# A change to a kernel

A Trainium2 kernel in Tile. Each change is traced through the code before it is run; then its result is given, and at the end why.

## The inputs

From the reference program:

~~~python
D_MODEL = 1024
BATCH = 1
SEQ = 2048
DEPTH = 1
HEAD_DIM = 64
RWKV_HEADS = 8
RWKV_WIDTH = RWKV_HEADS * HEAD_DIM
DECAY_LORA = 32
AAA_LORA = 32
ATTN_HEADS = 8
ATTN_WIDTH = ATTN_HEADS * HEAD_DIM
MIX_WIDTH = RWKV_WIDTH + ATTN_WIDTH
Q_RANK = 256
KV_RANK = 128
IDX_HEADS = 4
IDX_DIM = 64
TOPK_MAX = 256
Q_BLOCK = 128
NORM_EPS = 1e-6
LN_EPS = 1e-5
GN_EPS = 64e-5
SHIFT_SIZES = [RWKV_WIDTH, RWKV_WIDTH, RWKV_WIDTH, DECAY_LORA, AAA_LORA]
SHIFT_COLS = sum(SHIFT_SIZES)
IN_SIZES = [SHIFT_COLS, RWKV_WIDTH, Q_RANK, KV_RANK, IDX_DIM, IDX_HEADS, ATTN_WIDTH]
IN_COLS = sum(IN_SIZES)
SHIFT_SPLITS = np.cumsum(SHIFT_SIZES)[:-1].tolist()
IN_SPLITS = np.cumsum(IN_SIZES)[:-1].tolist()
kernel_name = "hymba_rwkv7_dsa_hybrid"
_drawn_inputs = setup_inputs
def setup_inputs(seed: int = 0) -> dict:
    key = jax.random.key(seed)
    ks = jax.random.split(key, 24)
    L = DEPTH
    f32 = jnp.float32
    nrm = lambda k, shape, scale: scale * jax.random.normal(k, shape, f32)
    gain = lambda k, shape: 1.0 + 0.05 * jax.random.normal(k, shape, f32)
    hd = (L, RWKV_HEADS, HEAD_DIM)
    return {
        "x": nrm(ks[0], (BATCH, SEQ, D_MODEL), 1.0),
        "norm_g": gain(ks[1], (L, D_MODEL)),
        "w_in": nrm(ks[2], (L, D_MODEL, IN_COLS), D_MODEL ** -0.5),
        "mu_shift": jax.random.uniform(ks[3], (L, SHIFT_COLS), f32),
        "w0": jax.random.uniform(ks[4], (L, RWKV_WIDTH), f32, -2.0, 2.0),
        "w_up": nrm(ks[5], (L, DECAY_LORA, RWKV_WIDTH), 0.5 * DECAY_LORA ** -0.5),
        "a0": nrm(ks[6], (L, RWKV_WIDTH), 0.5),
        "a_up": nrm(ks[7], (L, AAA_LORA, RWKV_WIDTH), 0.5 * AAA_LORA ** -0.5),
        "k_k": 0.85 + 0.05 * jax.random.normal(ks[8], hd, f32),
        "k_a": gain(ks[9], hd),
        "r_k": nrm(ks[10], hd, 0.1),
        "gn_g": gain(ks[11], hd),
        "gn_b": nrm(ks[12], hd, 0.02),
        "q_norm_g": gain(ks[13], (L, Q_RANK)),
        "kv_norm_g": gain(ks[14], (L, KV_RANK)),
        "w_uq": nrm(ks[15], (L, Q_RANK, ATTN_WIDTH), Q_RANK ** -0.5),
        "w_uk": nrm(ks[16], (L, ATTN_HEADS, KV_RANK, HEAD_DIM), KV_RANK ** -0.5),
        "w_uv": nrm(ks[17], (L, ATTN_HEADS, KV_RANK, HEAD_DIM), KV_RANK ** -0.5),
        "w_qidx": nrm(ks[18], (L, Q_RANK, IDX_HEADS * IDX_DIM), Q_RANK ** -0.5),
        "kidx_g": gain(ks[19], (L, IDX_DIM)),
        "kidx_b": nrm(ks[20], (L, IDX_DIM), 0.02),
        "w_out": nrm(ks[21], (L, MIX_WIDTH, D_MODEL), MIX_WIDTH ** -0.5),
        "final_g": gain(ks[22], (D_MODEL,)),
    }
def setup_inputs(seed=0):
    import zlib
    import numpy as np
    out = dict(_drawn_inputs(seed))
    spreads = {}
    factors = {'k_k': 200.0,
     'gn_g': 9.408,
     'gn_b': 24.479,
     'q_norm_g': 6.994,
     'kv_norm_g': 8.0,
     'kidx_g': 7.665,
     'kidx_b': 8.0,
     'w_up': 2.828,
     'k_a': 2.845,
     'r_k': 2.78}
    for name, (base, spread) in spreads.items():
        noise = np.random.default_rng([zlib.crc32(name.encode()), seed]).standard_normal(out[name].shape)
        drawn = base * np.exp(spread * noise) if base else spread * noise
        out[name] = __import__('jax').numpy.asarray(drawn.astype(out[name].dtype))
    for name, factor in factors.items():
        out[name] = (out[name] * factor).astype(out[name].dtype)
    return out
~~~

## The kernel

This version passes the check below. Parts that the changes do not touch are left out, as marked.

~~~python
from contextlib import ExitStack, contextmanager
import concourse.bass as bass
import concourse.tile as tile
from concourse import mybir
from concourse._compat import with_exitstack
F32 = mybir.dt.float32
F32R = mybir.dt.float32r
BF16 = mybir.dt.bfloat16
I32 = mybir.dt.int32
U16 = mybir.dt.uint16
F16 = mybir.dt.float16
AF = mybir.ActivationFunctionType
OP = mybir.AluOpType
AX = mybir.AxisListType
PSUM = bass.MemoryType.PSUM
T = 2048
D = 1024
NB = 16
NG = 4
KD = 8
HD = 64
NP = 4
TOPK = 256.0
BIG = 2.0 ** 100
STEPS = 12
LOW = -3.0e38
DEC = 0.6065306597126334
C_R, C_K, C_V, C_WD, C_GR, C_QD, C_KV, C_KI, C_WI, C_GA = (
    0, 512, 1024, 1536, 1600, 2112, 2368, 2496, 2560, 2564)
@with_exitstack
def kernel_body(ctx: ExitStack, tc: tile.TileContext, x, norm_g, w_in, mu_shift, w0, w_up, a0, a_up,
# ... lines 32 to 34 left out
    V, S, G, PE = nc.vector, nc.scalar, nc.gpsimd, nc.tensor
    dma = nc.sync.dma_start
    uid = [0]
    def nm(s):
        uid[0] += 1
        return f"{s}_{uid[0]}"
    consts = ctx.enter_context(tc.tile_pool(name="consts", bufs=1))
    def const(shape, dt, name):
        return consts.tile(shape, dt, name=name, tag=name)
    def dram(shape, dt, name):
        return tc.dram_tile(shape, dt, name=name)
# ... lines 46 to 59 left out
    def on_act(b):
        return b % 2 == 0
# ... lines 62 to 77 left out
    def colvec(ap, n, name):
        t = const([128, n], F32, name)
        dma(t, ap.rearrange("(n p) -> p n", p=128))
        return t
    def vectors():
        mu_r = colvec(mu_shift[0, 0:1536], 12, "mu_r")
        om_r = const([128, 12], F32, "om_r")
        V.tensor_scalar(om_r, mu_r, -1.0, 1.0, op0=OP.mult, op1=OP.add)
        mu_w = const([128, 1], F32, "mu_w")
        for s in range(2):
            dma(mu_w[s * 64:(s + 1) * 64], mu_shift[0, 1536:1600].rearrange("(p o) -> p o", o=1))
        om_w = const([128, 1], F32, "om_w")
        V.tensor_scalar(om_w, mu_w, -1.0, 1.0, op0=OP.mult, op1=OP.add)
        w0c = colvec(w0[0], 4, "w0c")
        a0c = colvec(a0[0], 4, "a0c")
        kkc = colvec(k_k[0].rearrange("h d -> (h d)"), 4, "kkc")
        kac = colvec(k_a[0].rearrange("h d -> (h d)"), 4, "kac")
        oka = const([128, 4], F32, "oka")
        V.tensor_scalar(oka, kac, -1.0, 1.0, op0=OP.mult, op1=OP.add)
        qgc = colvec(q_norm_g[0], 2, "qgc")
        kvgc = colvec(kv_norm_g[0], 1, "kvgc")
        kig = const([128, 1], F32, "kig")
        kib = const([128, 1], F32, "kib")
        for s in range(2):
            dma(kig[s * 64:(s + 1) * 64], kidx_g[0].rearrange("(p o) -> p o", o=1))
            dma(kib[s * 64:(s + 1) * 64], kidx_b[0].rearrange("(p o) -> p o", o=1))
        rkc = colvec(r_k[0].rearrange("h d -> (h d)"), 4, "rkc")
        gng = colvec(gn_g[0].rearrange("h d -> (h d)"), 4, "gng")
        gnb = colvec(gn_b[0].rearrange("h d -> (h d)"), 4, "gnb")
        return dict(mu_r=mu_r, om_r=om_r, mu_w=mu_w, om_w=om_w, w0c=w0c, a0c=a0c, kkc=kkc, kac=kac, oka=oka, qgc=qgc, kvgc=kvgc, kig=kig, kib=kib, rkc=rkc, gng=gng, gnb=gnb)
    def rpow(out_ap, in_ap):
        G.tensor_tensor(out_ap, in_ap, mhalf[:in_ap.shape[0], :in_ap.shape[-1]], op=OP.pow)
    def f32(ap):
        return ap.bitcast(F32)
    @contextmanager
    def later(n=1):
        old = tc.cur_priority
        tc.cur_priority = old + n * 1000000
        yield
        tc.cur_priority = old
    def pools(stack, name, side):
        return (stack.enter_context(tc.tile_pool(name=name, bufs=1, side=side, reuse_waits="tile")),
                stack.enter_context(tc.tile_pool(name=name + "p", bufs=1, side=side, space=PSUM, reuse_waits="tile")))
    with ExitStack() as left, ExitStack() as right:
        env = dict(locals())
        with ExitStack() as sl:
            env["ps_"], env["pss"] = pools(sl, "pS", "left")
            with ExitStack() as sr:
                env["pa"], env["ps"] = pools(sr, "pX", "right")
                phase_as(env)
# ... lines 128 to 131 left out
        env["pa"], env["ps"] = pools(left, "pT", "left")
        with later(2):
            behind = phase_t(env)
        env["pa"], env["ps"] = pools(right, "pW", "right")
        V.tensor_reduce(any_bad, bad, axis=AX.X, op=OP.max)
        rows = env["ps"].tile([128, 512], F32, name="rows", tag="po", bufs=3)
        PE.matmul(rows[0:1, 0:1], any_bad, ones1, start=True, stop=True)
        V.tensor_scalar(flag, rows[0:1, 0:1], 0.5, None, op0=OP.is_gt)
        with later(3):
            phase_w(env, behind)
    redo = nc.values_load(flag, min_val=0, max_val=1)
    with tc.If(redo > 0):
        again(env)
    if dbg:
        for n in dbg:
            v = locals().get(n)
            for i, t in enumerate(v if isinstance(v, list) else [v]):
                if t is None:
                    continue
                if t.dtype == F32R:
                    t = f32(t)
                o = nc.dram_tensor(f"dbg_{n}_{i}", list(t.shape), t.dtype, kind="ExternalOutput").ap()
                dma(o, t)
class NS:
    def __init__(self, d):
        self.__dict__.update(d)
def picker(e, tls, KI, wi_a, wi_s, fast, spare=None):
# ... lines 159 to 179 left out
    def queries(j):
# ... lines 181 to 187 left out
        for hp in range(2):
            pq = e.pss.tile([128, 2, 256], F32, name=nm("lg"), tag="lg", bufs=2)
# ... lines 190 to 200 left out
    def scores(b, qh, ql):
# ... lines 202 to 204 left out
        for c0 in range(0, n, 512):
            w = min(512, n - c0)
            wp = max(w, 256)
            for h in range(4):
                lg = e.pss.tile([128, 512], F32, name=nm("lg"), tag="lg", bufs=2)
# ... lines 210 to 224 left out
    def setup_fast():
        for i in range(STEPS + 1):
            V.memset(halves[:, i:i + 1], 0.5 ** (i + 1))
        V.memset(powers[:, 0:1], -1.0)
        V.memset(powers[:, 1:3], -2.0 / 3.0)
        for i in range(8):
            V.memset(iota8[:, i:i + 1], i + 1.0)
    def quick(b, xs, on_act):
        n = (b + 1) * 128
        TE = G if on_act else V
# ... lines 235 to 243 left out
        def col(i, w=1):
            return st[:, i:i + w]
# ... lines 246 to 301 left out
    def exact(b, xs, on_act):
# ... lines 303 to 316 left out
        def col(i):
            return st[:, i:i + 1]
# ... lines 319 to 335 left out
        def rejected(cnt0, thr, res):
            c = st[:, cnt0:cnt0 + 16]
            if on_act:
                V.tensor_scalar(c, c, float(n), 0.5, op0=OP.add, op1=OP.mult)
            V.scalar_tensor_tensor(c, c, thr, c, op0=OP.is_lt, op1=OP.mult)
            V.tensor_reduce(col(res), c, axis=AX.X, op=OP.max)
# ... lines 342 to 359 left out
        V.memset(col(42), 0.0)
        for i, c0 in enumerate(range(0, n, 512)):
            w = min(512, n - c0)
            xc = xs[:, c0:c0 + w]
# ... lines 364 to 374 left out
    def choose(js):
        for j in js:
            qh, ql = queries(j)
            for b in (2 * j, 2 * j + 1):
                xs = scores(b, qh, ql)
                with e.later():
                    (quick if fast else exact)(b, xs, e.on_act(b))
                yield
    def setup():
        setup_s()
        if fast:
            setup_fast()
    return setup, choose
def again(env):
    e = NS(env)
    with ExitStack() as st:
        e.ps_, e.pss = e.pools(st, "pS", "left")
        def tls(shape, dt, tag, bufs=1):
            return e.ps_.tile(shape, dt, name=e.nm(tag), tag=tag, bufs=bufs)
        KI = tls([128, T], F32R, "KI")
# ... lines 395 to 399 left out
        for _ in choose(range(7, 0, -1)):
            pass
    with ExitStack() as st:
        env["pa"], env["ps"] = e.pools(st, "pT", "left")
        phase_t(env)
    with ExitStack() as st:
        env["pa"], env["ps"] = e.pools(st, "pW", "right")
        phase_w(env)
def phase_as(env):
# ... lines 409 to 412 left out
    def tl(shape, dt, tag, bufs=1):
        return pa.tile(shape, dt, name=nm(tag), tag=tag, bufs=bufs)
    def pst(shape, tag, bufs=1):
        return ps.tile(shape, F32, name=nm(tag), tag=tag, bufs=bufs)
    def t2(dt=F32):
        return tl([128, 512], dt, "t2", 6)
    def tls(shape, dt, tag, bufs=1):
        return e.ps_.tile(shape, dt, name=nm(tag), tag=tag, bufs=bufs)
    gb = tl([128, D], F32, "gb")
    dma(gb, bass.AP(tensor=e.norm_g.tensor, offset=e.norm_g.offset, ap=[[0, 128], [1, D]]))
    KI = tls([128, T], F32R, "KI")
# ... lines 424 to 426 left out
    def spare(b):
        if b not in spares:
            spares[b] = tl([128, D], F32, "xt", 2)
        return spares[b]
# ... lines 431 to 434 left out
    def lora_weights():
        raw = tl([128, KD, 128], F32, "wraw", 1).rearrange("p a b -> p (a b)").rearrange("p (a b) -> p a b", a=2)
        V.memset(raw, 0.0)
        for s in (0, 64):
            dma(raw[s:s + 32, 0, :], e.w_up[0])
            dma(raw[s + 32:s + 64, 1, :], e.a_up[0])
        S.activation(w2s, raw, AF.Copy)
        V.tensor_tensor(w2s[64:128], raw[64:128], f32(w2s)[64:128], op=OP.subtract)
    def load_w(cols, pad=False, raw=None):
        if raw is None:
            raw = tl([128, KD, 128], F32, "wraw", 1)
        src = e.w_in[0].rearrange("(k p) c -> p k c", p=128)
        if pad:
            G.memset(raw, 0.0)
        for t0, s0, w in cols:
            dma(raw[:, :, t0:t0 + w], src[:, :, s0:s0 + w])
        wh = tl([128, KD, 128], F32R, "wh", 3)
        wl = tl([128, KD, 128], F32R, "wl", 3)
        S.activation(wh, raw, AF.Copy)
        V.tensor_tensor(wl, raw, f32(wh), op=OP.subtract)
        return wh, wl
    XH, XL = {}, {}
    def x_group(g):
        xh = tl([128, KD, 512], F32R, "xh", 2)
        xl = tl([128, KD, 512], F32R, "xl", 2)
        XH[g], XL[g] = xh, xl
        for tb in range(4 * g, 4 * g + 4):
            xt = tls([128, T], F32, "xs", 2)[:, :D] if tb % 4 >= 2 else tl([128, D], F32, "xt", 2)
            dma(xt, e.x[0, tb * 128:(tb + 1) * 128, :])
            st = tl([128, 4], F32, "xst", 4)
            tcol = slice((tb % 4) * 128, (tb % 4) * 128 + 128)
            S.activation(xl[:, :, tcol], xt.rearrange("p (k c) -> p k c", k=KD), AF.Square, accum_out=st[:, 0:1])
            V.tensor_scalar(st[:, 1:2], st[:, 0:1], 1.0 / D, 1e-6, op0=OP.mult, op1=OP.add)
            rpow(st[:, 2:3], st[:, 1:2])
            V.scalar_tensor_tensor(xt, xt, st[:, 2:3], gb, op0=OP.mult, op1=OP.mult)
            for hf in range(2):
                pt = pst([128, 4, 128], "tr", 2)
                for k in range(4):
                    kk = hf * 4 + k
                    PE.transpose(pt[:, k], xt[:, kk * 128:(kk + 1) * 128], ident)
                sl = (slice(None), slice(hf * 4, hf * 4 + 4), slice((tb % 4) * 128, (tb % 4) * 128 + 128))
                S.activation(xh[sl], pt, AF.Copy)
                V.tensor_tensor(xl[sl], pt, f32(xh)[sl], op=OP.subtract)
        if g >= 2:
            dma(e.d_x[g - 2][0], f32(xh))
            dma(e.d_x[g - 2][1], f32(xl))
    def x_again(g):
        XH[g] = tl([128, KD, 512], F32R, "xh", 2)
        XL[g] = tl([128, KD, 512], F32R, "xl", 2)
        G.dma_start(XH[g], e.d_x[g - 2][0])
        G.dma_start(XL[g], e.d_x[g - 2][1])
    def proj(w, g):
        wh, wl = w
        pm = pst([128, 512], "pm", 3)
        for k in range(KD):
            PE.matmul(pm, wh[:, k], XH[g][:, k], start=k == 0, stop=False)
            PE.matmul(pm, wh[:, k], XL[g][:, k], start=False, stop=False)
            PE.matmul(pm, wl[:, k], XH[g][:, k], start=False, stop=k == KD - 1)
        return pm
    def shift(pm, blk, mu, om):
        m1 = tl([128, 513], F32, "m1", 1)
        G.tensor_copy(m1[:, 0:1], carry[:, blk:blk + 1])
        S.activation(m1[:, 1:513], pm, AF.Copy, scale=mu)
        xs = t2()
        V.scalar_tensor_tensor(xs, pm, om, m1[:, 0:512], op0=OP.mult, op1=OP.add)
        G.tensor_copy(carry[:, blk:blk + 1], m1[:, 512:513])
        return xs
    def row_rsqrt(sqs, ncol, scale, eps, floor=None):
        sm = pst([128, 512], "sm", 1)
        rhs = e.ones1 if ncol == 1 else e.ones2
        for tb in range(4):
            for i, sq in enumerate(sqs):
                PE.matmul(sm[:, tb * ncol:(tb + 1) * ncol], sq[:, tb * 128:(tb + 1) * 128], rhs,
                          start=i == 0, stop=i == len(sqs) - 1)
        ss = tl([128, 16], F32, "ss", 2)
        n = 4 * ncol
        if floor is None:
            V.tensor_scalar(ss[:, :n], sm[:, :n], scale, eps, op0=OP.mult, op1=OP.add)
        else:
            V.tensor_scalar(ss[:, :n], sm[:, :n], floor, None, op0=OP.max)
        rs = tl([128, 16], F32, "rs", 2)
        rpow(rs[:, :n], ss[:, :n])
        return rs
    def row_spread(rs, ncol):
        pb = pst([128, 512], "tr", 2)
        w = 128 // ncol
        if ncol == 2:
            rx = t2()
            V.tensor_copy(rx.rearrange("p (a b) -> p a b", b=w), rs[:, :8, None].to_broadcast([128, 8, w]))
        for tb in range(4):
            src = rs[:, tb:tb + 1].to_broadcast([128, 128]) if ncol == 1 else rx[:, tb * 128:tb * 128 + 128]
            PE.transpose(pb[:, tb * 128:(tb + 1) * 128], src, ident)
        return pb
    def split(t, h, l):
        S.activation(h, t, AF.Copy)
        V.tensor_tensor(l, t, f32(h), op=OP.subtract)
    def split_store(t, dst, sl):
        h = t2(F32R)
        l = t2(F32R)
        split(t, h, l)
        dma(dst[0][sl], f32(h))
        dma(dst[1][sl], f32(l))
    uq = {}
    def query_weights():
        raw = tls([128, 2, 512], F32, "eq", 1)
        dma(raw, e.w_uq[0].rearrange("(k p) c -> p k c", p=128))
        for i in range(2):
            uq[i] = tls([128, 2, 512], F32R, "x16", 2)
        S.activation(uq[0], raw, AF.Copy, scale=0.125)
        V.scalar_tensor_tensor(uq[1], raw, 0.125, f32(uq[0]), op0=OP.mult, op1=OP.subtract)
    def index_proj(g, ws):
        t = t2()
        S.activation(t[0:68], proj(ws[0], g)[0:68], AF.Copy)
        qr, sqs = [], []
        for j in range(2):
            pm = proj(ws[1 + j], g)
            qr.append(t2())
            S.activation(qr[j], pm, AF.Copy)
        return t, qr
    def index_group(g, t, qr):
        sqs = []
        for j in range(2):
            sqs.append(t2())
            S.activation(sqs[j], qr[j], AF.Square)
        rsq = row_rsqrt(sqs, 1, 1.0 / 256, 1e-6)
        pt = pst([128, 4, 64], "tr", 2)
        for k in range(4):
            PE.transpose(pt[:, k], t[0:64, k * 128:(k + 1) * 128], ident[0:64, 0:64])
        kn = t2().rearrange("p (a b c) -> p a b c", a=4, b=2)
        st = tl([128, 4, 6], F32, "bst", 2)
        mv = tl([128, 4, 2], F32, "bmv", 2)
        rs = tl([128, 4], F32, "brs", 2)
        for k in range(4):
            V.bn_stats(st[:, k], pt[:, k])
            V.bn_aggr(mv[:, k], st[:, k])
        ve = tl([128, 4], F32, "bve", 2)
        V.tensor_scalar(ve, mv[:, :, 1], 1e-5, None, op0=OP.add)
        rpow(rs, ve)
        for k in range(4):
            V.tensor_scalar(kn[:, k], pt[:, k][:, None, :].to_broadcast([128, 2, 64]),
                            mv[:, k, 0:1], rs[:, k:k + 1], op0=OP.subtract, op1=OP.mult)
        pk = pst([128, 512], "tr", 2)
        for k in range(4):
            PE.transpose(pk[:, k * 128:(k + 1) * 128], kn[:, k].rearrange("p a b -> p (a b)"), ident)
        kf = t2()
        V.tensor_scalar(kf, pk, e.kig, e.kib, op0=OP.mult, op1=OP.add)
        sl = slice(g * 512, g * 512 + 512)
        S.activation(KI[:, sl], kf, AF.Copy)
        V.tensor_tensor(KI[64:128, sl], kf[64:128], f32(KI)[64:128, sl], op=OP.subtract)
        pt = pst([128, 4, 4], "sm", 1)
        for k in range(4):
            PE.transpose(pt[:, k], t[64:68, k * 128:(k + 1) * 128], ident[64:68, 64:68])
        S.activation(wi_a[:, 4 * g:4 * g + 4], pt, AF.Abs, scale=0.5)
        S.activation(wi_s[:, 4 * g:4 * g + 4], pt, AF.Sign)
        pb = row_spread(rsq, 1)
        ch = tls([128, 2, 512], F32R, "qh")
        cl = tls([128, 2, 512], F32R, "ql")
        for j in range(2):
            V.scalar_tensor_tensor(qr[j], qr[j], e.qgc[:, j:j + 1], pb, op0=OP.mult, op1=OP.mult)
            split(qr[j], ch[:, j], cl[:, j])
        dma(e.d_cq[0][:, :, sl], f32(ch))
        dma(e.d_cq[1][:, :, sl], f32(cl))
        for p in range(NP):
            pq = pst([128, 512], "pm", 3)
            cs = slice(p * 128, p * 128 + 128)
            for j in range(2):
                PE.matmul(pq, uq[0][:, j, cs], ch[:, j], start=j == 0, stop=False)
                PE.matmul(pq, uq[0][:, j, cs], cl[:, j], start=False, stop=False)
                PE.matmul(pq, uq[1][:, j, cs], ch[:, j], start=False, stop=j == 1)
            split_store(pq, e.d_q, (slice(None), p, sl))
    def lora(pm, g):
        xs = shift(pm, 12, e.mu_w, e.om_w)
        for r0 in (0, 64):
            S.activation(xs[r0:r0 + 32], xs[r0:r0 + 32], AF.Tanh)
        wh = tl([128, 512], F32R, "lh", 1)
        wl = tl([128, 512], F32R, "ll", 1)
        S.activation(wh, xs, AF.Copy)
        V.tensor_tensor(wl, xs, f32(wh), op=OP.subtract)
        def part(p, which, bias, dst):
            def finish():
                pl = pst([128, 512], "tr", 2)
                sl = slice(p * 128, p * 128 + 128)
                PE.matmul(pl, w2s[:, which, sl], wh, start=True, stop=False)
                PE.matmul(pl, w2s[:, which, sl], wl, start=False, stop=True)
                at = t2()
                S.activation(at, pl, AF.Sigmoid, bias=bias[:, p:p + 1])
                dma(dst[p][:, g * 512:g * 512 + 512], at)
            return finish
        return [part(p, *x) for p in range(NP) for x in ((1, e.a0c, e.d_a), (0, e.w0c, e.d_sw))]
    ukv = {}
    def latent_weights():
        raw = tl([128, KD, 128], F32, "wraw", 1).rearrange("p a b -> p (a b)").rearrange("p (a b) -> p a b", a=2)
        dma(raw[:, 0].rearrange("p (h d) -> p h d", h=8), e.w_uk[0].rearrange("h r d -> r h d"))
        dma(raw[:, 1].rearrange("p (h d) -> p h d", h=8), e.w_uv[0].rearrange("h r d -> r h d"))
        for i, n in enumerate(("wh", "wl")):
            ukv[i] = tl([128, KD, 128], F32R, n, 3).rearrange("p a b -> p (a b)").rearrange("p (a b) -> p a b", a=2)
        split(raw, ukv[0], ukv[1])
    def latent(pm, g):
        t = t2()
        S.activation(t, pm, AF.Copy)
        sq = t2()
        S.activation(sq, t, AF.Square)
        rs = row_rsqrt([sq], 1, 1.0 / 128, 1e-6)
        parts = []
        wh, wl = ukv[0], ukv[1]
        def norm():
            pb = row_spread(rs, 1)
            V.scalar_tensor_tensor(t, t, e.kvgc, pb, op0=OP.mult, op1=OP.mult)
            parts.extend((t2(F32R), t2(F32R)))
            split(t, *parts)
        def keys_of(p):
            def job():
                h, l = parts
                pk = pst([128, 512], "tr", 2)
                ws = slice(p * 128, p * 128 + 128)
                PE.matmul(pk, wh[:, 0, ws], h, start=True, stop=False)
                PE.matmul(pk, wh[:, 0, ws], l, start=False, stop=False)
                PE.matmul(pk, wl[:, 0, ws], h, start=False, stop=True)
                split_store(pk, e.d_kt, (slice(None), p, slice(g * 512, g * 512 + 512)))
            return job
        def values_of(k):
            def job():
                h, l = parts
                pv = pst([128, 512], "tr", 2)
                ts = slice(k * 128, k * 128 + 128)
                PE.matmul(pv, h[:, ts], wh[:, 1], start=True, stop=False)
                PE.matmul(pv, l[:, ts], wh[:, 1], start=False, stop=False)
                PE.matmul(pv, h[:, ts], wl[:, 1], start=False, stop=True)
                v = t2()
                V.tensor_copy(v, pv)
                dma(e.d_vt[:, 4 * g + k], v.rearrange("p (a b) -> p a b", a=NP))
            return job
        return [norm] + [f(i) for i in range(4) for f in (keys_of, values_of)]
    def keys(p):
        def job(pm, g):
            gsl = slice(g * 512, g * 512 + 512)
            ks = shift(pm, 4 + p, e.mu_r[:, 4 + p:5 + p], e.om_r[:, 4 + p:5 + p])
            dma(e.d_k[p][:, gsl], ks)
            sq = t2()
            S.activation(sq, ks, AF.Square, scale=e.kkc[:, p:p + 1])
            rs = row_rsqrt([sq], 2, None, None, floor=1e-24)
            def finish():
                pb = row_spread(rs, 2)
                kk = t2()
                V.scalar_tensor_tensor(kk, ks, e.kkc[:, p:p + 1], pb, op0=OP.mult, op1=OP.mult)
                dma(e.d_kk[p][:, gsl], kk)
            return finish
        return job
    def shifted(p, blk, dst):
        def job(pm, g):
            xs = shift(pm, blk + p, e.mu_r[:, blk + p:blk + p + 1], e.om_r[:, blk + p:blk + p + 1])
            dma(dst[p][:, g * 512:g * 512 + 512], xs)
        return job
    def gate(p, dst):
        def job(pm, g):
            sg = t2()
            S.activation(sg, pm, AF.Silu)
            dma(dst[p][:, g * 512:g * 512 + 512], sg)
        return job
    jobs = dict(kv=([(0, C_KV, 128)], latent), lora=([(0, C_WD, 64), (64, C_WD, 64)], lora))
    for p in range(NP):
        c = p * 128
        jobs.update({f"r{p}": ([(0, C_R + c, 128)], shifted(p, 0, e.d_r)), f"gr{p}": ([(0, C_GR + c, 128)], gate(p, e.d_gr)),
                     f"k{p}": ([(0, C_K + c, 128)], keys(p)), f"v{p}": ([(0, C_V + c, 128)], shifted(p, 8, e.d_v)),
                     f"ga{p}": ([(0, C_GA + c, 128)], gate(p, e.d_ga))})
    def visit(gs, rounds, nxt=()):
        late = []
        for i, names in enumerate(rounds):
            some = [(load_w(jobs[n][0]), jobs[n][1]) for n in names.split()]
            if "kv" in names.split():
                latent_weights()
            for gi, g in enumerate(gs):
                for w, job in some:
                    pm = proj(w, g)
                    for _ in range(2):
                        if late:
                            late.pop(0)()
                    f = job(pm, g)
                    if f:
                        late += f if isinstance(f, list) else [f]
                if i == len(rounds) - 1:
                    while late:
                        late.pop(0)()
                    if nxt:
                        x_again(nxt[gi])
            yield
    def index_weights():
        raws = tls([128, 2, KD, 128], F32, "xm", 1)
        ws = [load_w([(0, C_KI, 64), (64, C_WI, 4)], pad=True)]
        if not hasattr(e, "kig"):
            e.__dict__.update(e.vectors())
            env.update(e.__dict__)
        return ws + [load_w([(0, C_QD + j * 128, 128)], raw=raws[:, j]) for j in range(2)]
    def mix(*gens):
        while next(gens[0], gens) is not gens:
            for x in gens[1:]:
                next(x, None)
    order = (2, 3, 0, 1)
    x_group(2)
    ws = index_weights()
    query_weights()
    x_group(3)
    for i, g in enumerate(order):
        t, qr = index_proj(g, ws)
        index_group(g, t, qr)
        if i < 2:
            x_group(order[i + 2])
    lora_weights()
    stored = dma(e.d_ki, f32(KI))
    with tc.issue_after(stored.ins):
        dma(e.d_wo, e.w_out[0].rearrange("(m p) d -> p m d", p=128))
    dma(e.d_wi, wi)
    setup_s()
    shares = choose((7, 6, 5, 4, 3, 1, 2))
    for _ in range(2):
        next(shares)
    mix(visit((0, 1), ["r0 gr0 k0", "lora v0 ga0", "kv r1", "gr1 k1", "v1 ga1", "r2 gr2", "k2 v2", "ga2 r3", "gr3 k3",
                       "v3 ga3"], (2, 3)), shares)
    mix(visit((2, 3), ["r0 gr0 k0", "lora v0 ga0", "kv r1", "gr1 k1", "v1 ga1", "r2 gr2", "k2 v2", "ga2 r3 gr3",
                       "k3 v3 ga3"]), shares)
    for _ in shares:
        pass
def phase_r(env):
    e = NS(env)
    nc, tc, pa, ps, dma, V, S, G, PE, f32, rpow, nm, ident = (
        e.nc, e.tc, e.pr, e.psr, e.dma, e.V, e.S, e.G, e.PE, e.f32, e.rpow, e.nm, e.ident)
    C = 64
    NC = 4
    W = 2 * C
    NU = 2 * NC
    HALF = (slice(0, 64), slice(64, 128))
    Q = [slice(32 * q, 32 * q + 32) for q in range(4)]
    ORDER = mybir.DependencyInfo(mybir.DependencyClass.NoSync, mybir.DependencyReason.DATA)
    def tl(shape, dt, tag, bufs=1):
        return pa.tile(shape, dt, name=nm(tag), tag=tag, bufs=bufs)
    def pst(shape, tag, bufs=1):
        return ps.tile(shape, F32, name=nm(tag), tag=tag, bufs=bufs)
    restart = tl([128, NC, C], F32, "restart")
    V.memset(restart, 1.0)
    V.memset(restart[:, :, 0:1], 0.0)
    mask = tl([128, 2, 2, C], F32, "mask")
    V.memset(mask, 1.0)
    for i in range(2):
        V.memset(mask[HALF[i], i, 0], -1.0)
        V.memset(mask[64 * i:64 * i + 32, i, 0, 32:64], 1.0)
        for hs in HALF:
            for m, op in ((0, OP.is_gt), (1, OP.is_ge)):
                G.affine_select(mask[hs, i, m], mask[hs, i, m], pattern=[[1, C]], base=0, channel_multiplier=-1,
                                compare_op=op, fill=0.0)
    hsum = tl([128, 2, 64], F32, "hsum")
    V.memset(hsum, 0.0)
    for h in range(2):
        V.memset(hsum[HALF[h], h], 1.0)
    SB = []
    for j in range(2):
        SB.append(tl([128, 2, 2, 2, 64], F32, f"S{j}"))
        G.memset(SB[j], 0.0)
    fl = lambda t: t.rearrange("p a b -> p (a b)")
    def prep(tq, i, eC, scaled_after):
        sl = slice(tq * W, tq * W + W)
        u = NS(dict(ps=(i, 2 + i), sl=sl, i=i))
        ld = tl([128, 5, NC, C], F32, "ld", 2)
        u.vt = tl([128, 2, C + W], F32, "vt", 4)
        dma(ld.rearrange("p q (g o) c -> p q g (o c)", g=2),
            e.d_rw.rearrange("p q (g i) t -> p q g i t", i=2)[:, :, :, i, sl])
        v = e.d_v4.rearrange("p (g i) t -> p g i t", i=2)[:, :, i]
        if tq:
            dma(u.vt, v[:, :, tq * W - C:tq * W + W])
        else:
            dma(u.vt[:, :, C:], v[:, :, sl])
        if not tq:
            G.memset(u.vt[:, :, 0:C], 0.0)
        sw, kk, a, r, k = (ld[:, n] for n in range(5))
        u.r = r
        half = [slice(2 * g, 2 * g + 2) for g in range(2)]
        L = tl([128, NC, C], F32, "L")
        V.tensor_tensor_scan(fl(L), fl(restart), fl(sw), 0.0, OP.mult, OP.add)
        eL = eLs[i]
        S.activation(eL[:, :, 1:], L, AF.Exp, scale=-DEC)
        S.activation(L, L, AF.Exp, scale=DEC)
        u.eC = eC[:, i]
        S.activation(u.eC, eL[:, :, C], AF.Copy)
        u.X = tl([128, NC, 2, C], F32, "X", 6)
        u.BK = tl([128, NC, 2, C], F32, "BK", 4)
        bp, kp = u.BK[:, :, i], u.BK[:, :, 1 - i]
        V.tensor_tensor(bp, kk, a, op=OP.mult)
        ka = tl([128, NC, C], F32, "ka")
        for p, hf in zip(u.ps, half):
            V.tensor_scalar(ka[:, hf], a[:, hf], e.kac[:, p:p + 1], e.oka[:, p:p + 1], op0=OP.mult, op1=OP.add)
        V.tensor_tensor(k, k, ka, op=OP.mult)
        V.tensor_tensor(kp, k, L, op=OP.mult)
        V.tensor_tensor(bp, bp, L, op=OP.mult)
        V.tensor_tensor(u.X[:, :, 0], kk, eL[:, :, 0:C], op=OP.mult)
        V.tensor_tensor(u.X[:, :, 1], r, eL[:, :, 1:], op=OP.mult)
        u.E = tl([128, 2, NC, 2 * C], F32, "E", 6)
        mk = mask[:, i].rearrange("p a b -> p (a b)")[:, None, :].to_broadcast([128, NC, 2 * C])
        pe = [pst([128, NC, 2 * C], "rp", 2) for h in range(2)]
        for c in range(NC):
            for h in range(2):
                PE.matmul(pe[h][:, c], u.BK[HALF[h], c].rearrange("p a b -> p (a b)"),
                          u.X[HALF[h], c].rearrange("p a b -> p (a b)"), start=True, stop=True)
        for h in range(2):
            V.tensor_tensor(u.E[:, h], pe[h], mk, op=OP.mult)
        for p, hf in zip(u.ps, half):
            V.scalar_tensor_tensor(r[:, hf], r[:, hf], e.rkc[:, p:p + 1], k[:, hf], op0=OP.mult, op1=OP.mult)
        pb = pst([128, 2, W], "rp", 2)
        PE.matmul(fl(pb), fl(hsum), fl(u.r), start=True, stop=True)
        u.bv = tl([128, 2, W], F32, "bv", 8)
        V.tensor_tensor(u.bv, pb, u.vt[:, :, C:], op=OP.mult)
        bk = u.BK.rearrange("p c a b -> p c (a b)")
        with tc.issue_after(scaled_after):
            G.tensor_tensor(bk, bk, u.eC[:, :, None].to_broadcast([128, NC, 2 * C]), op=OP.mult)
        return u
    def prep2(u):
        u.BT = tl([128, NC, 128], F32, "BT", 4)
        u.SV = tl([128, NC, 128], F32, "SV", 4)
        pt = pst([128, NC, 128], "rp", 2)
        for c in range(NC):
            PE.transpose(pt[:, c], u.BK[:, c].rearrange("p a b -> p (a b)"), ident)
        S.activation(u.BT, pt, AF.Copy)
        pt = pst([128, NC, 128], "rp", 2)
        for c in range(NC):
            g, o = divmod(c, 2)
            if u.i:
                PE.transpose(pt[0:64, c], u.vt[:, g, (o + 1) * C:(o + 2) * C], ident)
            else:
                PE.transpose(pt[:, c], u.vt[:, g, o * C:o * C + 128], ident)
        hs = HALF[1 - u.i]
        S.activation(u.SV[hs], pt[hs], AF.Copy)
    def systems(us):
        du = e.dram([2, 2, NU, 32, 32], F32, nm("du"))
        A = tl([128, 32, 32], F32, "A")
        for i, u in enumerate(us):
            for k in range(2):
                ps_ = slice(64 * i + k * 32, 64 * i + k * 32 + 32)
                dma(du[i, k].rearrange("u s t -> s u t"),
                    u.E[ps_, :, :, k * 32:k * 32 + 32].rearrange("s h c t -> s (h c) t"))
        dma(A.rearrange("l s t -> l (s t)"),
            du.rearrange("i k u s t -> (i k u) (s t)")[None].to_broadcast([4, 32, 1024]))
        return A
    def inverse(A):
        dx = e.dram([2, 2, NU, 32, 32], F32, nm("dx"))
        Xr = tl([128, 8, 32], F32, "Xr")
        G.memset(Xr, 0.0)
        for j in range(4):
            G.memset(Xr.rearrange("p i t -> p (i t)")[32 * j:32 * j + 32, j:256:36], 1.0)
        tmp = tl([128, 8, 32], F32, "Xtmp")
        for s in range(31):
            m, w = s // 4 + 1, 31 - s
            G.tensor_tensor(tmp[:, :m, :w], Xr[:, :m, s:s + 1].to_broadcast([128, m, w]),
                            A[:, s:s + 1, s + 1:].to_broadcast([128, m, w]), op=OP.mult)
            m_ = G.tensor_tensor(Xr[:, :m, s + 1:], Xr[:, :m, s + 1:], tmp[:, :m, :w], op=OP.add)
        dma(dx.rearrange("i k u (r j) t -> j (i k u) r t", j=4), Xr)
        TT = tl([128, NU, 32], F32, "TT", 2)
        for i in range(2):
            for k in range(2):
                dma(TT[Q[2 * i + k]], dx[i, k].rearrange("u s t -> s u t"))
        return TT, m_.ins
    def chain(us, TT, eC, y, n, o):
        j = (2 * n + o) % 2
        S0, S1 = SB[j], SB[1 - j]
        slots = [(i, g, h) for g in range(2) for h in range(2) for i in range(2)]
        def read(plane, pr):
            first = {}
            for g, i in ((0, 0), (0, 1), (1, 0), (1, 1)):
                m = PE.matmul(pr[HALF[i], g], us[i].X[:, 2 * g + o, plane], fl(S0[:, i, g]),
                              start=i not in first, stop=False, skip_group_check=True)
                if i in first:
                    tc.add_manual_dep(m.ins, first[i].ins.name, ORDER, reason="first of its half")
                else:
                    first[i] = m
            for i, g, h in slots:
                rows = slice(0, 128) if plane else HALF[1 - i]
                m = PE.matmul(pr[HALF[i], g, HALF[h]], us[i].E[rows, h, 2 * g + o, plane * C:plane * C + C],
                              us[i].SV[rows, 2 * g + o, HALF[h]], start=False, stop=True, skip_group_check=True)
                tc.add_manual_dep(m.ins, first[i].ins.name, ORDER, reason="first of its half")
            return pr
        def solve(k):
            for i, g, h in slots:
                r = Q[2 * i + k]
                PE.matmul(pz[r, g, HALF[h]], TT[r, h * NC + 2 * g + o], R[r, g, HALF[h]], start=True, stop=True,
                          skip_group_check=True)
            for i, u in enumerate(us):
                r = Q[2 * i + k]
                S.activation(u.SV[r, o::2], pz[r], AF.Copy, scale=-1.0)
        R = tl([128, 2, 128], F32, "R")
        both = pst([128, 2, 2, 128], "ch", 1)
        pr, pz = read(0, both[:, 0]), both[:, 1]
        S.activation(R, pr, AF.Copy)
        SP = tl([128, 2, 2, 64], F32, "SP")
        for h in range(2):
            V.tensor_tensor(SP[HALF[h]], S0[HALF[h], :, :, h],
                            eC[HALF[h]].rearrange("p i (g o) -> p i g o", o=2)[:, :, :, o:o + 1].to_broadcast([64, 2, 2, 64]),
                            op=OP.mult)
        solve(0)
        for i, g, h in slots:
            c = 2 * g + o
            PE.matmul(pr[Q[2 * i + 1], g, HALF[h]], us[i].E[Q[2 * i], h, c, 32:64], us[i].SV[Q[2 * i], c, HALF[h]],
                      start=False, stop=True, skip_group_check=True)
        for i in range(2):
            S.activation(R[Q[2 * i + 1]], pr[Q[2 * i + 1]], AF.Copy)
        solve(1)
        pS = pst([128, 2, 2, 64], "ch", 1)
        for i, g, h in slots:
            PE.matmul(pS[HALF[h], i, g], us[i].BT[:, 2 * g + o, HALF[h]], us[i].SV[:, 2 * g + o, HALF[h]],
                      start=True, stop=True)
        for h in range(2):
            m = V.tensor_tensor(S1[HALF[h], :, :, h], pS[HALF[h]], SP[HALF[h]], op=OP.add)
        S.activation(y[:, o::2], read(1, pst([128, 2, 128], "rp", 2)), AF.Copy)
        return m.ins
    def tail_norm(y):
        yv = y.rearrange("t c (h i) -> t (c h) i", h=2)
        st = tl([128, 3, NU], F32, "gst", 2)
        V.tensor_reduce(st[:, 0], yv, axis=AX.X, op=OP.add)
        V.tensor_scalar(st[:, 0], st[:, 0], 1.0 / 64, None, op0=OP.mult)
        bc = lambda a: a[:, :, None].to_broadcast([128, NU, 64])
        V.tensor_tensor(yv, yv, bc(st[:, 0]), op=OP.subtract)
        sq = tl([128, NU, 64], F32, "ysq")
        S.activation(sq, yv, AF.Square)
        V.tensor_reduce(st[:, 1], sq, axis=AX.X, op=OP.add)
# ... lines 955 to 958 left out
    def tail_out(us, y):
        pt = pst([128, NC, 2, C], "ch", 1)
        for c in range(NC):
            PE.transpose(pt[:, c].rearrange("p a b -> p (a b)"), y[:, c], ident)
        for i, u in enumerate(us):
            yo = tl([128, 2, W], F32, "yo", 2)
            gr = tl([128, 2, W], F32, "gr", 2)
            dma(gr, e.d_gr4.rearrange("p (g i) t -> p g i t", i=2)[:, :, u.i, u.sl])
            for g, p in enumerate(u.ps):
                S.activation(yo[:, g].rearrange("p (a b) -> p a b", a=2), pt[:, 2 * g:2 * g + 2, i], AF.Identity,
                             scale=e.gng[:, p:p + 1], bias=e.gnb[:, p:p + 1])
# ... lines 970 to 976 left out
    N = T // W
    def behind(ins):
        return tc.issue_after(ins) if ins else ExitStack()
    def begin(n):
        return NS(dict(n=n, eC=tl([128, 2, NC], F32, "eC", 4), us=[]))
    batch = {}
    first = G.memset(eLs[0][:, :, 0:1], 1.0).ins
    with e.later():
        for n in range(2):
            batch[n] = b = begin(n)
# ... lines 987 to 994 left out
    for n in range(N):
        b = batch.pop(n)
        new = batch[n + 2] = begin(n + 2) if n + 2 < N else None
        nx = batch.get(n + 1)
        with e.later():
            if nx:
                nx.TT, first = inverse(nx.A)
            if b0:
                with behind(first):
                    tail_norm(y0)
            if new:
                with behind(state):
                    new.us.append(prep(n + 2, 0, new.eC, first))
        y = tl([128, NC, 128], F32, "y", 2)
        state = chain(b.us, b.TT, b.eC, y, n, 0)
        with e.later():
            if nx:
                for u in nx.us:
                    prep2(u)
            if new:
                with behind(state):
                    new.us.append(prep(n + 2, 1, new.eC, first))
                new.A = systems(new.us)
        state = chain(b.us, b.TT, b.eC, y, n, 1)
        with e.later():
            if b0:
                tail_out(b0.us, y0)
        y0, b0 = y, b
    with e.later():
        tail_norm(y0)
        tail_out(b0.us, y0)
def phase_t(env):
# ... lines 1027 to 1029 left out
    C = 512
    HALF = (slice(0, 64), slice(64, 128))
    def tl(shape, dt, tag, bufs=1):
        return pa.tile(shape, dt, name=nm(tag), tag=tag, bufs=bufs)
    def pst(shape, tag, bufs=1):
        return ps.tile(shape, F32, name=nm(tag), tag=tag, bufs=bufs)
# ... lines 1036 to 1041 left out
    KT, VT, Q, MK, GA = {}, {}, {}, {}, {}
    def chunk_in(p, c):
        cs = slice(c * C, c * C + C)
        k = tl([128, 2, C], F32R, "kt", 4)
        for i in range(2):
            dma(f32(k)[HALF[i]], e.d_kt[i][:, p, cs].rearrange("(h d) t -> d h t", h=2))
        v = tl([128, 4, 128], F32, "vt", 5)
        dma(v, e.d_vt[:, 4 * c:4 * c + 4, p])
        KT[p, c], VT[p, c] = k, v
    def queries_in(p, c):
        Q[p, c] = []
        for i in range(2):
            q = tl([128, 2, 256], F32R, f"q{i}", 2)
            for s in range(2):
                dma(f32(q)[HALF[s]], e.d_q[i][:, p, c * 256:c * 256 + 256].rearrange("(h d) t -> d h t", h=2))
            Q[p, c].append(q)
    def load(p, b):
        if b % 4 == 0:
            chunk_in(p, b // 4)
        if b % 2 == 0:
            queries_in(p, b // 2)
        mk = MK[p, b] = tl([128, T], BF16, "mk", 3)
        dma(mk[:, :(b + 1) * 128], e.d_mask[b])
        ga = GA[p, b] = tl([128, 128], F32, "ga", 5)
        return dma(ga, e.d_ga[p][:, b * 128:b * 128 + 128]).ins
    def scores(p, b, out):
# ... lines 1068 to 1073 left out
        sums = tl([128, 2], F32, "sums", 3)
        for nt, c0 in enumerate(range(0, n, C)):
            w = min(C, n - c0)
            wp = max(w, 256)
# ... lines 1078 to 1094 left out
        rs = tl([128, 2, 2], F32R, "rs", 2)
# ... lines 1096 to 1107 left out
        def weights(kb, m):
            pt = pst([128, 2, 2, 128], "tr", 2)
            for i in range(m):
                for h in range(2):
                    PE.transpose(pt[:, i, h], rows[h][:, (kb + i) * 128:(kb + i) * 128 + 128], ident)
            w = tl([128, 2, 2, 128], F32, "pt", 4)
            S.activation(w[:, :m], pt[:, :m], AF.Copy)
            return w
        def values(kb, m, w):
            for i in range(m):
                v = VT[p, (kb + i) // 4]
                for h in range(2):
                    PE.matmul(po[HALF[h]], v[:, (kb + i) % 4, HALF[h]], w[:, i, h],
                              start=kb + i == 0, stop=kb + i == b)
# ... lines 1122 to 1135 left out
    load(*units[0])
    for i, u in enumerate(units + [None]):
        out = []
        ready, stores = stores, []
        if i + 1 < len(units):
            with tc.issue_after(load(*units[i + 1])):
                for x in ready:
                    dma(*x)
# ... lines 1144 to 1147 left out
        if last:
            parts.append(attend(*last))
        while parts:
            parts = [g for g in parts if next(g, parts) is not parts]
        last = (*u, *out) if u else None
    for x in stores:
        dma(*x)
    at = {b: i for i, (p, b) in enumerate(units) if p == NP - 1}
    return {b: marks[units[at[b] + 4]] for b in at if at[b] + 4 < len(units)}
def phase_w(env, behind={}):
# ... lines 1158 to 1160 left out
    def tl(shape, dt, tag, bufs=1):
        return pa.tile(shape, dt, name=nm(tag), tag=tag, bufs=bufs)
    def pst(shape, tag, bufs=1):
        return ps.tile(shape, F32, name=nm(tag), tag=tag, bufs=bufs)
    fg = tl([128, D], F32, "fg")
    dma(fg, bass.AP(tensor=e.final_g.tensor, offset=e.final_g.offset, ap=[[0, 128], [1, D]]))
    wh = tl([128, 8, D], F32R, "wh")
# ... lines 1168 to 1172 left out
    for tb in range(NB):
# ... lines 1174 to 1177 left out
        dma(yr, e.d_y[:, :, ts])
        with tc.issue_after(behind[tb]) if tb in behind else ExitStack():
            S.activation(yh, yr, AF.Copy)
        V.tensor_tensor(yl, yr, f32(yh), op=OP.subtract)
# ... lines 1182 to 1199 left out
_INS = ['x', 'norm_g', 'w_in', 'mu_shift', 'w0', 'w_up', 'a0', 'a_up', 'k_k', 'k_a', 'r_k', 'gn_g', 'gn_b',
        'q_norm_g', 'kv_norm_g', 'w_uq', 'w_uk', 'w_uv', 'w_qidx', 'kidx_g', 'kidx_b', 'w_out', 'final_g']
_OUTS = [((1, 2048, 1024), 'float32')]
def kernel(**inputs):
# ... lines 1204 to 1210 left out
    for name in _INS:
        a = _np.ascontiguousarray(inputs[name])
        arrays[f"in_{name}_dram"] = a
        args.append(nc.dram_tensor(f"in_{name}_dram", a.shape, _mybir.dt.from_np(a.dtype), kind="ExternalInput").ap())
    for i, (shape, dtype) in enumerate(_OUTS):
        dt = _mybir.dt.from_np(_np.dtype(dtype))
        args.append(nc.dram_tensor(f"out_{i}_dram", shape, dt, kind="ExternalOutput").ap())
    with _tile.TileContext(nc, schedule_with_timeline_sim=True) as tc:
        kernel_body(tc, *args)
    r = _run(nc, [arrays], core_ids=[0])
    return r.results[0]["out_0_dram"]
~~~

## The check

Each version is built for the chip and then run in the instruction-level simulator with its race detector on. The run must end, and the outputs must be finite and agree with the reference within bounds. A version can fail by a data race, a semaphore race, a deadlock, NaN or inf, wrong values, a read of memory that it has not written, or a refusal by the build. The simulator fills memory that was never written with NaN and refuses most reads of bytes that still belong to an earlier tile. Tile gives a tile its slot at its first write; tiles of one tag take their slots in the order in which the code first writes them, while other ready work may be reordered; a deadlock over slots is found when the kernel is built.

## Change 1, to the kernel above

~~~diff
--- before.py
+++ after.py
@@ -725,20 +725,32 @@
             e.__dict__.update(e.vectors())
             env.update(e.__dict__)
         return ws + [load_w([(0, C_QD + j * 128, 128)], raw=raws[:, j]) for j in range(2)]
-    def mix(*gens):
-        while next(gens[0], gens) is not gens:
-            for x in gens[1:]:
-                next(x, None)
+    def mix(main, other, skip):
+        for i, _ in enumerate(main):
+            if i not in skip:
+                next(other, None)
+    def gates(gs, rounds):
+        for names in rounds:
+            some = [(load_w(jobs[n][0]), jobs[n][1]) for n in names.split()]
+            for g in gs:
+                for w, job in some:
+                    job(proj(w, g), g)
     order = (2, 3, 0, 1)
     x_group(2)
     ws = index_weights()
     query_weights()
     x_group(3)
-    for i, g in enumerate(order):
+    for g in order[:2]:
         t, qr = index_proj(g, ws)
         index_group(g, t, qr)
-        if i < 2:
-            x_group(order[i + 2])
+    with e.later():
+        gates(order[:2], ["gr0 ga0 gr1", "ga1 gr2", "ga2 gr3 ga3"])
+    ws = index_weights()
+    for g in order[2:]:
+        x_group(g)
+    for g in order[2:]:
+        t, qr = index_proj(g, ws)
+        index_group(g, t, qr)
     lora_weights()
     stored = dma(e.d_ki, f32(KI))
     with tc.issue_after(stored.ins):
@@ -749,9 +761,8 @@
     for _ in range(2):
         next(shares)
     mix(visit((0, 1), ["r0 gr0 k0", "lora v0 ga0", "kv r1", "gr1 k1", "v1 ga1", "r2 gr2", "k2 v2", "ga2 r3", "gr3 k3",
-                       "v3 ga3"], (2, 3)), shares)
-    mix(visit((2, 3), ["r0 gr0 k0", "lora v0 ga0", "kv r1", "gr1 k1", "v1 ga1", "r2 gr2", "k2 v2", "ga2 r3 gr3",
-                       "k3 v3 ga3"]), shares)
+                       "v3 ga3"], (2, 3)), shares, (3, 6))
+    mix(visit((2, 3), ["r0 k0", "lora v0", "kv r1", "k1 v1", "r2 k2", "v2 r3", "k3 v3"]), shares, (2, 4, 6))
     for _ in shares:
         pass
 def phase_r(env):
~~~

### Trace

**Step 1. Hunks.**
- `mix` is now `mix(main, other, skip)`; it changes how often `choose` advances, with no buffers of its own.
- New `gates`: tags `wraw`, `wh`, `wl`, `pm`, `t2`; DRAM `d_gr`, `d_ga`, columns of groups 2 and 3.
- Prologue: groups 2 and 3 are indexed, gates run under `e.later()`, `index_weights()` runs again, then groups 0 and 1. Tags `xh`, `xl`, `xm`, `wh`, `wl`, `wraw`, `t2`.
- The second `visit` loses its gate jobs: seven rounds of two names, with skips (2, 4, 6).

**Step 2. Are any gate columns lost?** The gates rounds list gr0 ga0 gr1, ga1 gr2, ga2 gr3 ga3: all eight, for `order[:2]` = (2, 3). Visit (0, 1) still writes the other halves. The second visit keeps r0..r3, k0..k3, v0..v3, lora and kv. `gate` never touches `carry`, so the order 0, 1, 2, 3 that `shift` needs is kept. The coverage is complete.

**Step 3. Do the prologue's slots fit?** `wh` has 3 slots. The first `ws` takes 3 and is last read in `index_proj(3, ws)`; then come 3, 2 and 3 gate weights, then the new `ws`, which needs three after the gates' projections. `XH[2]` is last read by the gates before `x_group(0)` writes that slot. `raws` of tag `xm` is read only by the two splits in `load_w`. On the second call `hasattr(e, "kig")` is true, because the first call did `e.__dict__.update`. At each point in program order the slots are sufficient; lower priority alone makes no cycle.

**Step 4. `mix`.** `enumerate(main)` gives 10 and 7 trips; `next(other, None)` tolerates exhaustion, and the final `for _ in shares` drains the rest. No name is missing.

**Step 5. Second visit: how does `late` drain with fewer projections?** Each projection pops up to two entries before its job appends.
- Round 0 "r0 k0": r0/2 pops none; k0/2 appends 1; r0/3 pops it; k0/3 appends 1.
- Round 1 "lora v0": lora/2 pops 1, appends 8; v0/2 leaves 6; lora/3 leaves 4 and appends 8, making 12; v0/3 leaves 10, two of them from group 2.
- Round 2 "kv r1": kv/2 leaves 8, appends 9; r1/2 leaves 15; kv/3 leaves 13, appends 9; r1/3 leaves 20: two lora parts, then nine latent jobs of each group.

**Step 6. Does `lh` with one slot already block?** At lora/3 four readers of the old `lh` are still to come in the code. Those parts need only `tr` and `t2` slots, which are available: the new `xs` holds one `t2` slot until `lh` and `ll` are written, while each part's `at` goes to DRAM and is freed. Those matmuls may be scheduled ahead of the new write, as other ready work may be reordered. No cycle there.

**Step 7. Does `t2`, six slots in first-write order, still hold what is live?** Follow round 3, "k1 v1".
- Entering: `t` of latent group 2 and `t` of latent group 3 (call it t3) are live, as both `norm` jobs are pending.
- k1/2: pops the last two lora parts. `keys` then writes `ks`, which `finish` reads later, so it stays live. Its `sq` is freed after the `sm` matmuls. `rs` has 2 slots, both held by the pending norms, so this `rs` waits for the next pop.
- v1/2: pops `norm` of group 2 and `keys_of(0)`. `norm` writes h and l by `parts.extend((t2(F32R), t2(F32R)))` and `split`, then group 2's `t` is free. Live: t3, ks, h, l, four. `split_store` takes two more, six in all, and frees them after its DMAs.
- k1/3: pops `values_of(0)` and `keys_of(1)`, which fit. The job writes a second `ks`. Live: t3, ks, h, l, ks', five. Its `sq` takes the sixth slot and is freed by the `sm` matmuls.
- v1/3: pops `values_of(1)`, one `t2` tile, which fits, then `keys_of(2)`. `split_store` has `h = t2(F32R)` and `l = t2(F32R)`; `split` writes h by `S.activation(h, t, AF.Copy)` into the sixth slot, then `V.tensor_tensor(l, t, f32(h), op=OP.subtract)` needs a seventh while h is being read.

**Step 8. Can any of the six be released first?**
- Group 2's h and l are read by `values_of(2)`, `keys_of(3)` and `values_of(3)`, all later. The `t2` outputs of these come after the blocked l.
- t3 is released only by `norm` of group 3, whose `split(t, *parts)` writes two further `t2` tiles, behind the blocked one.
- `ks` and `ks'` are released by their `finish`, which first writes `kk = t2()`, also behind it.
- The new h is released only after l is computed from it.

Reordering does not help, since every releasing instruction writes, or depends on, a later tile of the same tag. The cycle is closed on every schedule.

**Step 9. Is the count an artefact that the old list would show too?** The old rounds "lora v0 ga0", "kv r1", "gr1 k1" give more projections: 6 entries remain after the lora round. `norm` and `keys_of(0)` of the first group are popped at r1 of the second group, and `norm` of the second group at k1 of the second group, before that job writes its `ks`. So the old list holds at most t3, h, l and one `ks` plus two temporaries before then: six. The removed gate projections were what advanced `late`. Visit (0, 1) still has them and is unaffected.

**Step 10. Remaining places.** `ukv` holds one `wh` slot while each later round loads two, which fits three. Shares draw from `e.ps_`, not from `t2`. The left-out parts (`setup_s`, most of `scores`, `queries`) do not bear on the `t2` count.

**Step 11. Forecast.** No data fault was found ahead of it. The second visit's round 3 asks for a seventh `t2` tile while all six slots are held by tiles released only by later writes of that tag. The build should find a deadlock over slots.

Verdict before the run: it deadlocks (chance of passing: 4 in 100).

### Result

The version deadlocked.

~~~text
DeadlockException: Deadlock detected!
Tile m1_1220_7047 (needed by I-7048, InstTensorCopy from kernel.py::496) is waiting for a slot of tag 'm1' of pool 'pX' (bufs=1); all of that tag's slots are held by m1_1177_6808.
Tile wraw_1257_7229 (needed by I-7230, InstDMACopy from kernel.py::450) is waiting for a slot of tag 'wraw' of pool 'pX' (bufs=1); all of that tag's slots are held by wraw_1254_7223.
Tile rs_1170_6764 (needed by I-6765, InstTensorTensor from kernel.py::109) is waiting for a slot of tag 'rs' of pool 'pX' (bufs=2); all of that tag's slots are held by rs_1125_6541, rs_1149_6652.
Tile wh_1255_7225 (needed by I-7227, InstActivation from kernel.py::453) is waiting for a slot of tag 'wh' of pool 'pX' (bufs=3); all of that tag's slots are held by wh_1097_6395, wh_1209_6995, wh_1212_7001.
Tile t2_1176_6803 (needed by I-6805, InstTensorTensor from kernel.py::530) is waiting for a slot of tag 't2' of pool 'pX' (bufs=6); all of that tag's slots are held by t2_1121_6530, t2_1145_6639, t2_1152_6685, t2_1153_6686, t2_1166_6751, t2_1175_6802.
Tile tr_1217_7037 (needed by I-7038, InstMatmult from kernel.py::650) is waiting for a slot of tag 'tr' of pool 'pXp' (bufs=2); all of that tag's slots are held by tr_1174_6798, tr_1215_7030.
Tile pm_1234_7114 (needed by I-7115, InstMatmult from kernel.py::490) is waiting for a slot of tag 'pm' of pool 'pXp' (bufs=3); all of that tag's slots are held by pm_1171_6766, pm_1214_7005, pm_1222_7054.
If the tiles on a line above must be live at the same time, raise bufs= for their tag or give some of them another tag.
  line 1229, in kernel: with _tile.TileContext(nc, schedule_with_timeline_sim=True) as tc:
~~~

## Trying a fix

Step 7 found it: `t2_1176` is the `l` of group 2's `keys_of(2)`; slots hold t3 (1121), `ks` (1145), `h`, `l` (1152, 1153), `ks'` (1166) and the new `h` (1175). `late` must advance faster in the second visit; more slots would cost space and leave the backlog.

~~~diff
--- before.py
+++ after.py
@@ -698,5 +698,5 @@
                      f"k{p}": ([(0, C_K + c, 128)], keys(p)), f"v{p}": ([(0, C_V + c, 128)], shifted(p, 8, e.d_v)),
                      f"ga{p}": ([(0, C_GA + c, 128)], gate(p, e.d_ga))})
-    def visit(gs, rounds, nxt=()):
+    def visit(gs, rounds, nxt=(), pops=2):
         late = []
         for i, names in enumerate(rounds):
@@ -707,5 +707,5 @@
                 for w, job in some:
                     pm = proj(w, g)
-                    for _ in range(2):
+                    for _ in range(pops):
                         if late:
                             late.pop(0)()
@@ -763,5 +763,5 @@
     mix(visit((0, 1), ["r0 gr0 k0", "lora v0 ga0", "kv r1", "gr1 k1", "v1 ga1", "r2 gr2", "k2 v2", "ga2 r3", "gr3 k3",
                        "v3 ga3"], (2, 3)), shares, (3, 6))
-    mix(visit((2, 3), ["r0 k0", "lora v0", "kv r1", "k1 v1", "r2 k2", "v2 r3", "k3 v3"]), shares, (2, 4, 6))
+    mix(visit((2, 3), ["r0 k0", "lora v0", "kv r1", "k1 v1", "r2 k2", "v2 r3", "k3 v3"], pops=3), shares, (2, 4, 6))
     for _ in shares:
         pass
~~~

With three pops, kv/3 reaches group 2's `norm`, and v1/2 pops its last values job and then group 3's `norm`, before `ks'` exists. The peak is group 3's `h` and `l`, both `ks` tiles and two temporaries: six, all temporaries self-releasing. `rs` stays at two, and two old lora parts follow the new `lh`, as in the old list. The denser jobs or a fault hidden behind the deadlock remain a risk. Chance of passing: 83 in 100.

The patched version passed the check.

The run confirms the fault gone: with three pops the second `visit` builds, and outputs agree; the patched version was not run on a chip. It cures the fault and keeps the gate rounds, `e.later()` and skips. It gives up some distance between a projection and its deferred job. The counts in the try hold. The version that deadlocked and the patched one differ only in the pops of the second `visit`, but no message prints how many `t2` tiles were live in the run that passed. `bufs` of `t2` is another place, with space unchecked.

## Why change 1 failed

Tiles of one tag are first written in code order, and a cycle over their slots is found when the kernel is built; the check states both. A tile that a queued job still reads keeps its slot, so the rate at which `late.pop(0)()` runs decides how many `t2` tiles are live.

Before the change, the gate projections supplied the pops that kept `late` short. `visit` (0, 1) keeps its gate names and needs no more than two pops per projection.

On a chip. The build stops while the instructions are being ordered, so no program exists and nothing reaches a chip.

The trace in hindsight. The forecast was right. Steps 7 and 8 decided it.

One false detail, in step 8: `ks` is freed by its `finish`, "which first writes `kk = t2()`". `row_spread(rs, 2)` runs before it and writes `rx = t2()` first. The cycle stands. Step 8 also leaves out why the remaining matmuls cannot read group 2's `h` and `l` early and free them. Tag `tr` has two slots: the message shows one held by `tr_1174`, the `pk` that the blocked `l` still has to read, and the other by `tr_1215`, the `pv` of `values_of(2)`, whose copy needs a later `t2` tile. So `keys_of(3)` waits for `tr_1217`.

Steps 2, 5 and 9 recount correctly. Step 10 rests on left-out lines where it says shares draw from `e.ps_`, and it is too wide: the printed `lg` tiles come from `e.pss`, and `spare`, whose use is left out, takes `xt` tiles from `pa`. Neither is `t2`, so the count stands.

The patched version keeps `with e.later():` around `gates` and builds, which bears out step 3's remark on lower priority.

To carry over. When a change alters how often a loop runs its deferred jobs, or what those jobs hold, recount the queue at every round and add the tiles that pending jobs hold to the live count of each tag against its `bufs`. A count above `bufs` is only a wait if some holder can be released without the waiting tile; it is a deadlock when every release depends on that tile or a later one of its tag, directly or through another tag.
